# A change to a kernel

A Trainium2 kernel in raw Bass. Each change is traced through the code before it is run; then its result is given, and at the end why.

## The inputs

From the reference program:

~~~python
D_MODEL = 1024
BATCH = 1
SEQ = 256
DEPTH = 2
N_MIXERS = 2
D_PLE = 256
D_FF = 2816
RMS_EPS = 1e-6
SSD_EXPAND = 2
SSD_D_INNER = SSD_EXPAND * D_MODEL
SSD_HEAD_DIM = 64
SSD_HEADS = SSD_D_INNER // SSD_HEAD_DIM
SSD_GROUPS = 8
SSD_D_STATE = 128
SSD_CONV = 5
SSD_CHUNK = 128
SSD_BC = SSD_GROUPS * SSD_D_STATE
SSD_CONV_DIM = SSD_D_INNER + 4 * SSD_BC
SSD_IN_DIM = SSD_D_INNER + SSD_CONV_DIM + 2 * SSD_HEADS
GRID_W = 64
NA_HEAD_DIM = 64
NA_HEADS = D_MODEL // NA_HEAD_DIM
NA_WIN_ROWS = 8
NA_WIN_COLS = 16
NA_QBLOCK_COLS = 16
NA_KBLOCK_COLS = NA_QBLOCK_COLS + NA_WIN_COLS
NA_RPB_ROWS = 2 * NA_WIN_ROWS - 1
NA_RPB_COLS = 2 * NA_WIN_COLS - 1
N_SSD_LAYERS = (DEPTH + 1) // 2
N_NA_LAYERS = DEPTH // 2
DEPTH_2 = 1
HEAD_DIM = 64
N_HEADS_SB = 8
N_HEADS_FOX = 8
N_HEADS_MOBA = 8
BRANCH_WIDTH = 8 * HEAD_DIM
N_BRANCH = 3
D_FF_2 = 4 * D_MODEL
Q_BLOCK = 128
MOBA_BLOCK = 256
MOBA_TOPK = 3
MOBA_Q_CHUNK = 32
NEG_INF = -1e30
FORGET_BIAS_INIT = 2.0
def setup_inputs(seed=0):
    out = dict(first_inputs(seed))
    for name, value in second_inputs(seed + 1).items():
        if name != "x":
            out[name + "_2"] = value
    return out
def setup_inputs(seed=0):
    import zlib
    import numpy as np
    out = dict(_drawn_inputs(seed))
    spreads = {}
    factors = {'ffn1_norm': 4.668,
     'ffn2_norm': 7.13,
     'ple_norm': 27.648,
     'ple_post_norm': 21.557,
     'ssd_d': 7.285,
     'ssd_norm': 4.05,
     'na_q_norm': 24.889,
     'na_k_norm': 28.426,
     'na_rpb': 64.0,
     'norm_mix_2': 7.272,
     'norm_mlp_2': 17.704,
     'norm_final_2': 7.432,
     'b_forget_2': 2.8}
    for name, (base, spread) in spreads.items():
        noise = np.random.default_rng([zlib.crc32(name.encode()), seed]).standard_normal(out[name].shape)
        drawn = base * np.exp(spread * noise) if base else spread * noise
        out[name] = __import__('jax').numpy.asarray(drawn.astype(out[name].dtype))
    for name, factor in factors.items():
        out[name] = (out[name] * factor).astype(out[name].dtype)
    return out
~~~

## The kernel

This version passes the check below. Parts that the changes do not touch are left out, as marked.

~~~python
from contextlib import ExitStack
import numpy as np
import concourse.bass as bass
from concourse import mybir
F32 = mybir.dt.float32
F32R = mybir.dt.float32r
ALU = mybir.AluOpType
ACT = mybir.ActivationFunctionType
AX = mybir.AxisListType.X
P = 128
D = 1024
EPS = 1e-6
BIG = 1e30
# ... lines 14 to 19 stand in the diff
C_CM = C_REL + 384
C_NA = C_CM + 128
# ... lines 22 to 57 left out
GROUPS = {
    "t_sums": "cum cumT dtm fcum fgm", "t_scores": "nscore tscore", "t_turned": "npT tturn xT", "t_values": "values tval",
    "a_gates": "aexp dtabs dtexp dtln lnd ct fabs fexp fln", "a_exp": "nexp texp sexp", "a_turned": "pt s2",
    "a_softplus": "spabs spexp spln", "a_split": "oThi oShi mixhi m_hi pThi", "a_nonlinear": "relu ftmp sig psig",
# ... lines 62 to 68 stand in the diff
    def __init__(self, sems, known):
        self.sems, self.known = sems, known
        self.noted, self.count = {}, {}
    def sig(self, name, *key, by=1):
        sem = SEMAPHORE.get(name, name)
        self.count[sem] = self.count.get(sem, 0) + by
        self.noted[(name,) + key] = self.count[sem]
        return self.sems[sem], by
    def at(self, name, *key):
        return SEMAPHORE.get(name, name), self.known[(name,) + key] if self.known else 0
class Lane:
    def __init__(self, e, sems):
        self.e, self.sems, self.met, self.n, self.ready = e, sems, {}, 0, 0
    def wait_ge(self, name, value):
        if self.met.get(name, 0) < value:
            self.e.wait_ge(self.sems[name], value)
            self.met[name] = value
# ... lines 86 to 92 left out
        self.make, self.held = make, {}
# ... lines 94 to 97 left out
def f(x):
    return x.bitcast(F32)
def flat(x):
    return x.rearrange("p a b -> p (a b)")
def wsrc(w, k0, nk, c0, nc_):
# ... lines 103 to 112 stand in the diff
        for c in range(11):
            if extra is not None and c in (0, 2):
# ... lines 115 to 124 stand in the diff
                p.add(("pgate", i, c, k), [wsrc(dr["ple_w_gate"][i], 4 * k, 4, c * 512, 512)], 4, 512)
    ffn(0, dr["ffn1_w_gu"][0], dr["ffn1_w_down"][0])
    w = dr["ssd_w_in"][0]
    p.add(("dt",), [wsrc(w, 0, 8, 8192, 64)], 8, 64)
    for label in SSD_TILES:
# ... lines 130 to 165 left out
    for c in range(2):
        for y in range(8):
            p.add(("mdown", c, y), [wsrc(dr["w_down_2"][0], 4 * y, 4, c * 512, 512)], 4, 512)
    return p
SSD_TILES = [label for g in range(7) for label in (("z", g), ("x", g), ("bc", g, 0), ("bc", g, 1))]
# ... lines 171 to 176 stand in the diff
QUARTERS = ((0, 0), (0, 1), (1, 0), (1, 1))
QK_COL = (0, 1536, 3080)
GCOL = [PR_N, PR_N + 8, PR_N + 16, PR_N + 24, PR_N + 32, PR_N + 40, PR_N + 48, PR_N + 56, PR_MIX2, PR_MLP2]
def part(label, t, c, nco=2):
# ... lines 181 to 183 left out
        self.ids, self.i, self.held = ids, 0, set()
    def take(self):
        while True:
            b = self.ids[self.i % len(self.ids)]
            self.i += 1
            if b not in self.held:
                self.held.add(b)
                return b
# ... lines 192 to 198 left out
    for what, x in uses:
# ... lines 200 to 234 left out
    for what, m in three_steps():
# ... lines 236 to 253 left out
        elif what in ("logs", "sums"):
# ... lines 255 to 258 left out
def half(label, t):
    return (("w_rel",) if t else ("half",)) + label
# ... lines 261 to 271 left out
def programs(dr, mem, banks, plan, ev):
    sig, at = ev.sig, ev.at
# ... lines 274 to 278 left out
    U, LO, SU, SL, NLO = (cst[:, x:x + P] for x in (C_U, C_LO, C_SU, C_SL, C_NLO))
# ... lines 280 to 293 stand in the diff
    diag = mem["s1"][:, 0, 0:256]
# ... lines 295 to 309 left out
    def named(label):
        return ("w_rel",) + label
    def chunk(c):
        return slice(c * 512, (c + 1) * 512)
# ... lines 314 to 321 left out
    xTs, gate, bcs, yhl = mem["xTs"], mem["gate"], mem["bc"], mem["yhl"]
# ... lines 323 to 350 left out
    def itself(g, t):
        F0, B1, _, _ = weights(g)
# ... lines 353 to 355 left out
    def across(g, d):
        F0, B1, _, _ = weights(g)
# ... lines 358 to 362 left out
    def ends_of(x):
        ap = list(x.ap)
        return bass.AP(x.tensor, x.offset, [list(ap[0]), [256, 2], [1, P]])
    def sync(S):
        e = S.e
# ... lines 368 to 382 stand in the diff
                S.wait_ge(*at("y", 7))
            e.dma_start(mem["pT"][:, :, :], dr["pT"][i]).then_inc(*sig("d_pt", i, by=16))
# ... lines 385 to 391 stand in the diff
        def begin(n, i):
            ks = OPENING[n][i]
            k, z = ks[0], ks[-1] + 1
            slot = wview("raw", n)
            for c, src in enumerate(plan.tiles[n][0]):
                e.dma_start(slot[:, k:z, 256 * c:256 * c + 256], src[:, k:z, :]).then_inc(*sig(f"d_k{n}{i}", by=16))
        def residual(t, c):
            e.dma_start(h[:, t, chunk(c)], xsrc[:, t, chunk(c)]).then_inc(*sig(f"d_x{t}{c}", by=16))
# ... lines 400 to 402 left out
        residual(0, 1)
        residual(1, 1)
# ... lines 405 to 416 stand in the diff
        for t in range(2):
            for c in range(2):
                S.wait_ge(*at("out", t, c))
                e.dma_start(outd[:, t, chunk(c)], xn[:, t, chunk(c)]).then_inc(*sig("d_out", t, c, by=16))
        S.wait_ge(*at("d_out", 1, 1))
        e.nop()
    def tensor(T):
        empties = {}
        def mm(out, lhsT, rhs, start, stop, skip=False):
            return T.e.matmul(out, lhsT, rhs, start=start, stop=stop, skip_group_check=skip)
        def tr(out, in_):
            return T.e.transpose(out, in_, ident)
        def clear(*bs):
            for b in bs:
                if b in empties:
                    T.wait_ge(*at(*empties[b]))
        def take(*label):
            n = T.n
            T.n += 1
# ... lines 436 to 442 stand in the diff
                mm(out, hi[:, k, j:j + P], rhi[:, k, :], k == 0, False)
                mm(out, hi[:, k, j:j + P], rlo[:, k, :], False, False)
                last = mm(out, lo[:, k, j:j + P], rhi[:, k, :], False, k == nk - 1)
            return last
        def tokmajor(outs, hi, lo, xhi, xlo, k0, nk, first, final, xw=None):
            for k in range(nk):
                for t in range(2):
                    xh, xl = (x[:, k0 + k, t * P:(t + 1) * P] for x in (xhi, xlo))
# ... lines 451 to 460 left out
                    for o, z in cols:
                        last = mm(o, xl, hi[:, k, z], False, final and k == nk - 1)
            return last
        def turn(r, t, c):
            b = turn_bank(r, t, c)
            clear(b)
            T.wait_ge(*at("d_c"))
            T.wait_ge(*at("h", r, t, c) if r else at(f"d_x{t}{c}"))
            for i in range(4):
                turned = tr(banks[b][:, i * P:(i + 1) * P], h[:, t, c * 512 + i * P:c * 512 + (i + 1) * P])
            turned.then_inc(*sig("turn", r, t, c))
            empties[b] = ("hTlo", r, t, 4 * c + 3)
        def token_block(la, lb, bs, xhi, xlo, xw=None, between=None):
# ... lines 474 to 477 left out
        def token_half(x, label, bs, xhi, xlo, xw=None):
# ... lines 479 to 494 left out
        def first_block(r, la, lb, bs, late=True):
# ... lines 496 to 511 left out
        def opening_block(la, lb, bs):
# ... lines 513 to 518 left out
            for x, label in enumerate((la, lb)):
# ... lines 520 to 523 left out
                hi, lo = wview("whi", n), wview("wlo", n)
                for k in range(4):
# ... lines 526 to 528 left out
                    for t in range(2):
                        xh, xl = (y[:, 4 * x + k, t * P:(t + 1) * P] for y in (hThi, hTlo))
                        T.wait_ge(*at("hThi", 0, t, 4 * x + k))
                        T.wait_ge(*at("w_hi", n, k))
                        mm(banks[bs[t]], xh, hi[:, k, :], x + k == 0, False)
                        T.wait_ge(*at("hTlo", 0, t, 4 * x + k))
                        mm(banks[bs[t]], xl, hi[:, k, :], False, False)
                        T.wait_ge(*at("w_lo", n, k))
# ... lines 537 to 543 stand in the diff
                held.append((label, hi, lo, k0))
                k0 += hi.shape[1]
            for t in range(2):
                for i, (label, hi, lo, kk) in enumerate(held):
                    nk = hi.shape[1]
                    for k in range(nk):
                        xh, xl = (y[:, kk + k, t * P:(t + 1) * P] for y in (xhi, xlo))
# ... lines 551 to 558 stand in the diff
                        last.then_inc(*sig(*half(label, 0)))
        acc0 = [[banks[2 * t + c] for c in range(2)] for t in range(2)]
        def residual_in(r, c, bs):
            for t in range(2):
                empties[bs[t]] = ("h", r, t, c)
        def down(name, xhi, xlo, tiles, r, turn_last):
            for c in range(2):
                bs = ACC[c]
                clear(*bs)
                for y in range(tiles - 2):
                    label = name + (c, y)
                    hi, lo = take(*label)
                    tokmajor([[banks[b]] for b in bs], hi, lo, xhi, xlo, 4 * y, 4, y == 0, False).then_inc(*sig(*named(label)))
# ... lines 572 to 582 stand in the diff
            def turn_a(c):
                b = 4 + c % 2
                clear(b)
                for j in range(2):
                    for t in range(2):
                        T.wait_ge(*at("fa", i, c, t))
# ... lines 589 to 591 left out
            for c in range(11):
# ... lines 593 to 597 left out
                elif c == 0:
                    first_block(r, la, lb, pair(c), r != 2)
                else:
# ... lines 601 to 607 stand in the diff
                for t in range(2):
                    b = 4 + t
                    clear(b)
# ... lines 611 to 624 left out
        def ple_first(i, c, between=None):
            label = ("pproj", i, c)
            hi, lo = take(*label)
# ... lines 628 to 950 left out
                half_tile("qkv", 2, x, 0)
                half_tile("qkv", 2, x, 1)
            transposes(0, 0, (4, 5))
            half_tile("qkv", 4, 0, 0)
            half_tile("qkv", 4, 0, 1)
            half_tile("qkv", 4, 1, 0)
            transposes(1, 0, (6, 7))
            half_tile("qkv", 4, 1, 1)
            scores(0)
            half_tile("qkv", 1, 0, 0)
            half_tile("qkv", 1, 0, 1)
            scores(1)
            half_tile("qkv", 1, 1, 0)
            turn_p(0)
            half_tile("qkv", 1, 1, 1)
            values(0)
            scores(2)
            half_tile("qkv", 3, 0, 0)
            turn_p(1)
            half_tile("qkv", 3, 0, 1)
            values(1)
            scores(3)
            half_tile("qkv", 3, 1, 0)
            turn_p(2)
            turned(0)
            half_tile("qkv", 3, 1, 1)
            values(2)
            half_tile("qkv", 5, 0, 0)
            turn_p(3)
            half_tile("qkv", 5, 0, 1)
            values(3)
            half_tile("qkv", 5, 1, 0)
            turned(1)
            half_tile("qkv", 5, 1, 1)
# ... lines 985 to 1066 left out
            def sums():
                b = thbank["sums"]
                clear(b)
                T.wait_ge(*at("lsg"))
                mm(banks[b][:, 0:8], U, lsg[:, 0, :], True, True)
                mm(banks[b][:, 8:16], U, lsg[:, 1, :], True, False)
                mm(banks[b][:, 8:16], one.to_broadcast([P, P]), lsg[:, 0, :], False, True).then_inc(*sig("fcum"))
                empties[b] = ("cq",)
# ... lines 1075 to 1190 left out
    def scalar(A):
# ... lines 1192 to 1194 left out
        def copy(out, in_, **kw):
            return e.activation(out, in_, ACT.Identity, **kw)
        def ahead(m):
# ... lines 1198 to 1207 stand in the diff
            n = A.n
            A.n += 1
            if tile[label] != n:
                raise ValueError(label)
            ahead(n + NSPL - hold)
        def square(r, t, c):
            if r == 0:
                A.wait_ge(*at(f"d_x{t}{c}"))
            else:
                A.wait_ge(*at("h", r, t, c))
            if r == 2:
                A.wait_ge(*at("xnT", 1, 3))
            act(xn[:, t, chunk(c)], h[:, t, chunk(c)], ACT.Square, scale=1.0 / 32,
                accum_out=ss[:, 2 * t + c:2 * t + c + 1]).then_inc(*sig("sq", r, t, c))
        def high(r, t, c):
            A.wait_ge(*at("turn", r, t, c))
            A.wait_ge(*at("d_p"))
            for i in range(4):
                k = 4 * c + i
                copy(turned_into(r)[0][:, k, t * P:(t + 1) * P], banks[turn_bank(r, t, c)][:, i * P:(i + 1) * P],
                     scale=prm[:, GCOL[r] + k:GCOL[r] + k + 1]).then_inc(*sig("hThi", r, t, k))
        def early_quarters(r):
            high(r, 0, 0)
            high(r, 1, 0)
        def early_squares(r):
            square(r, 0, 0)
            square(r, 1, 0)
        def late_quarters(r):
            high(r, 0, 1)
            square(r, 0, 1)
            square(r, 1, 1)
            high(r, 1, 1)
# ... lines 1240 to 1268 stand in the diff
                    ple_after(extra, 1)
                take("up", i, c, 0)
# ... lines 1271 to 1275 left out
                for t in range(2):
                    A.wait_ge(*at(*half(("up", i, c, 1), t)))
                    A.wait_ge(*at("rs", r, t))
# ... lines 1279 to 1286 stand in the diff
                    A.wait_ge(*at("turn_m", c, t))
                    copy(mem["mThi"][:, 4 * c:4 * c + 4, t * P:(t + 1) * P], split4(banks[4 + t])).then_inc(*sig("mThi", c, t))
# ... lines 1289 to 1555 left out
        def three():
# ... lines 1557 to 1634 left out
            for br in range(3):
                for c in range(2):
# ... lines 1637 to 1641 left out
                    for q in (0, 1):
                        if br == 2:
                            m = 2 * c + q
                            A.wait_ge(*at("mixed", 2, m))
                            copy(flat(mem["mixhi"][:, 2 * m:2 * m + 2, :]), flat(mix[:, 2 * m:2 * m + 2, :])).then_inc(*sig("mixhi", m))
            for c, k in QUARTERS:
                take("out3", c, k)
                if c == 1 and k == 0:
                    early_quarters(9)
                    early_squares(9)
# ... lines 1652 to 1658 stand in the diff
        e.dma_start(h[:, 0, chunk(0)], xsrc[:, 0, chunk(0)]).then_inc(*sig("d_x00", by=16))
        e.dma_start(prm[:, :], dr["prm"]).then_inc(*sig("d_p", by=16))
        e.dma_start(h[:, 1, chunk(0)], xsrc[:, 1, chunk(0)]).then_inc(*sig("d_x10", by=16))
        def begin(n, i):
            for k in OPENING[n][i]:
                A.wait_ge(*at(f"d_k{n}{i}"))
                copy(wview("whi", n)[:, k, :], wview("raw", n)[:, k, :]).then_inc(*sig("w_hi", n, k))
# ... lines 1666 to 1694 left out
    def vector(V):
        e = V.e
        def tt(out, a, b, op):
            return e.tensor_tensor(out, a, b, op)
        def stt(out, a, s, b, op0, op1):
            return e.scalar_tensor_tensor(out, a, s, b, op0, op1)
        def ahead(m):
# ... lines 1702 to 1711 stand in the diff
            V.n += 1
            if tile[label] != n:
                raise ValueError(label)
            ahead(n + NSPL - hold)
        def mean_square(r, t):
            V.wait_ge(*at("sq", r, t, 1))
            e.tensor_scalar(ms[:, t:t + 1], ss[:, 2 * t:2 * t + 1], ss[:, 2 * t + 1:2 * t + 2], EPS, ALU.add, ALU.add).then_inc(*sig("ms", r, t))
        def low(r, t, c):
            V.wait_ge(*at("hThi", r, t, 4 * c + 3))
            for i in range(4):
                k = 4 * c + i
                hi, lo = (x[:, k, t * P:(t + 1) * P] for x in turned_into(r))
                stt(lo, banks[turn_bank(r, t, c)][:, i * P:(i + 1) * P], prm[:, GCOL[r] + k:GCOL[r] + k + 1], f(hi), ALU.mult, ALU.subtract).then_inc(*sig("hTlo", r, t, k))
        def early_quarters(r):
            low(r, 0, 0)
            low(r, 1, 0)
        def late_quarters(r):
            low(r, 0, 1)
            mean_square(r, 0)
            mean_square(r, 1)
            low(r, 1, 1)
        def residual(r, t, c, event, b, scalar):
            V.wait_ge(*at(*event))
            stt(h[:, t, chunk(c)], banks[b], scalar, h[:, t, chunk(c)], ALU.mult, ALU.add).then_inc(*sig("h", r, t, c))
        def scaled(t):
            V.wait_ge(*at("rs", 1, t))
            for c in range(2):
                e.tensor_scalar(xn[:, t, chunk(c)], h[:, t, chunk(c)], rstd(1, t), None, ALU.mult).then_inc(*sig("xn", 1, t, c))
        def down(name, tiles, r, scalars):
            for c in range(2):
                for y in range(tiles):
                    if c and y == 0:
                        for t in range(2):
                            residual(r, t, 0, half(name + (0, tiles - 1), t), ACC[0][t], scalars[t])
                    if c == 0 or y < tiles - 1:
# ... lines 1747 to 1775 stand in the diff
                    ple_after(extra, 1)
                take("up", i, c, 0)
# ... lines 1778 to 1782 left out
                for t in range(2):
                    V.wait_ge(*at("ftmp", i, c, t))
# ... lines 1785 to 1792 stand in the diff
                    V.wait_ge(*at("mThi", c, t))
                    dst = (slice(None), slice(4 * c, 4 * c + 4), slice(t * P, (t + 1) * P))
                    tt(mem["mTlo"][dst], split4(banks[4 + t]), f(mem["mThi"][dst]), ALU.subtract).then_inc(*sig("mTlo", c, t))
# ... lines 1796 to 2172 left out
                    e.tensor_copy(cq[:, :, :], split3(banks[thbank["sums"]][:, 0:16])).then_inc(*sig("cq"))
# ... lines 2174 to 2233 left out
        for t in range(2):
            V.wait_ge(*at("rs", 10, t))
            V.wait_ge(*at("d_row", 2))
            for c in range(2):
                stt(xn[:, t, chunk(c)], h[:, t, chunk(c)], rstd(10, t), mem["row"][:, chunk(c)], ALU.mult, ALU.mult).then_inc(*sig("out", t, c))
    def gpsimd(G):
# ... lines 2240 to 2254 stand in the diff
                G.wait_ge(*at("d_c"))
                tt(rstd(r, t), ms[:, t:t + 1], minus_half[:, t:t + 1], ALU.pow).then_inc(*sig("rs", r, t))
        def ple_rstd(i):
            for t in range(2):
                G.wait_ge(*at("pms", i, t))
                tt(st[:, 14 + t:15 + t], st[:, 12 + t:13 + t], minus_half[:, t:t + 1], ALU.pow).then_inc(*sig("prs", i, t))
# ... lines 2261 to 2270 left out
        def natt():
            def roots(i):
                c6 = NA_CHUNKS[i]
                which, c = c6 // 2, c6 % 2
                for t in range(2):
                    slot = 2 * which + t
# ... lines 2277 to 2301 left out
            bias(7)
# ... lines 2303 to 2325 stand in the diff
        rstds(9)
        rstds(10)
    return dict(S=sync, T=tensor, A=scalar, V=vector, G=gpsimd)
def layout(nc):
    at = [16512]
    mem = {}
    def put(name, shape, dt=F32, offset=None):
        size = int(np.prod(shape[1:])) * 4
        o = at[0] if offset is None else offset
        mem[name] = nc.alloc_sbuf_tensor_at(name, list(shape), dt, offset=o)
        if offset is None:
            at[0] += (size + 63) // 64 * 64
        return o + (size + 63) // 64 * 64
# ... lines 2339 to 2345 left out
    hT0 = at[0]
    put("hThi", [P, 8, 256], F32R)
    put("hTlo", [P, 8, 256], F32R)
    a0 = at[0]
# ... lines 2350 to 2354 left out
    def phase(*items):
# ... lines 2356 to 2359 left out
            raise ValueError(f"{items[-1][0]} ends at {o}")
# ... lines 2361 to 2366 stand in the diff
    put("fm", [P, 2, 512], F32, z + 72 * 1024)
    phase(("xTs", [P, 16, 256]), ("gate", [P, 16, 256]), ("bc", [P, 8, 4, 256]))
# ... lines 2369 to 2395 left out
    mem = layout(nc)
    with ExitStack() as ctx:
        banks = [ctx.enter_context(nc.psum_tensor(f"bank{i}", [P, 512], F32))[:, :] for i in range(8)]
        sems = Names(lambda name: ctx.enter_context(nc.semaphore("s_" + name)))
        plan = plan_of(dr)
# ... lines 2401 to 2409 left out
            engines["S"](Lane(e, sems))
        @block.scalar
        def _(e):
            engines["A"](Lane(e, sems))
        @block.vector
        def _(e):
            engines["V"](Lane(e, sems))
        @block.gpsimd
        def _(e):
            engines["G"](Lane(e, sems))
        @block.tensor
        def _(e):
            engines["T"](Lane(e, sems))
# ... lines 2423 to 2429 left out
def kernel(**inputs):
# ... lines 2431 to 2446 left out
    for name, v in arrays.items():
        ins["in_" + name] = v
        dr[name] = nc.dram_tensor("in_" + name, v.shape, F32, kind="ExternalInput").ap()
    dr["cum"] = nc.dram_tensor("cum", (4, 32, P), F32, kind="Internal").ap()
    dr["out"] = nc.dram_tensor("out_0", (1, 256, D), F32, kind="ExternalOutput").ap()
# ... lines 2452 to 2454 left out
~~~

## The check

Each version is built for the chip and then run in the instruction-level simulator with its race detector on. The run must end, and the outputs must be finite and agree with the reference within bounds. A version can fail by a data race, a semaphore race, a deadlock, NaN or inf, wrong values, a read of memory that it has not written, or a refusal by the build. The simulator fills memory that was never written with NaN and refuses most reads of bytes that still belong to an earlier tile.

## Change 1, to the kernel above

~~~diff
--- before.py
+++ after.py
@@ -14,6 +14,7 @@
 TOP = 3e38
 NRAW, NSPL = 4, 3
 TILE = 2048
+PAIRS = 7
 C_ID, C_HALF = 0, 128
 C_U, C_LO, C_SU, C_SL, C_NLO = (130 + 128 * i for i in range(5))
 C_REL = 770
@@ -62,7 +63,8 @@
     "v_gates": "fgT dtT zs dt dta dtadd dtpos nml later fgadd lsg cq yms qgain pms", "v_max": "nmax tmax", "v_recip": "nrec trec",
     "v_weights": "nnorm tfin", "v_logits": "tadd", "v_split": "oSlo oTlo mixlo m_lo pTlo", "v_qstat": "qss qms",
     "v_mix": "lifted mixed", "g_rstd": "rs prs qrs yrs", "t_products": "cbf cbb", "t_outputs": "y yrow", "v_weigh": "wmul wsum least",
-    "a_weigh": "exps", "v_outputs": "yev yg yTlo", "a_outputs": "yThi ysq",
+    "a_weigh": "exps", "v_outputs": "yev yg yTlo", "a_outputs": "yThi ysq", "g_differences": "dpair droot dsum",
+    "g_sums": "tfirst tsecond tsum", "g_merged": "h12 h22", "v_merged": "h11 um wm h21 h22p h12p",
 }
 SEMAPHORE = {name: group for group, names in GROUPS.items() for name in names.split()}
 class Events:
@@ -103,10 +105,14 @@
     return w[k0 * P:(k0 + nk) * P, c0:c0 + nc_].rearrange("(k p) c -> p k c", p=P)
 class Plan:
     def __init__(self):
-        self.tiles, self.index = [], {}
+        self.tiles, self.index, self.raws, self.raw_of = [], {}, [], {}
     def add(self, label, pieces, a, b):
-        self.index[label] = len(self.tiles)
+        n = len(self.tiles)
+        self.index[label] = n
         self.tiles.append((pieces, a, b))
+        if pieces:
+            self.raw_of[n] = len(self.raws)
+            self.raws.append(n)
 def plan_of(dr):
     p = Plan()
     def ffn(i, up, down, extra=None):
@@ -115,10 +121,18 @@
                 p.add(("pproj", extra, c // 2), [wsrc(dr["ple_w_proj"][extra], 0, 2, c * 256, 512)], 2, 512)
             for k in range(2):
                 p.add(("up", i, c, k), [wsrc(up, 4 * k, 4, x * 2816 + c * 256, 256) for x in range(2)], 4, 512)
-        for c in range(2):
-            for y in range(6):
-                nk = min(4, 22 - 4 * y)
-                p.add(("down", i, c, y), [wsrc(down, 4 * y, nk, c * 512, 512)], nk, 512)
+        def rest(c, y):
+            k0, nk = REST[c, y]
+            p.add(("down", i, c, y), [wsrc(down, k0, nk, c * 512, 512)], nk, 512)
+        rest(0, 0)
+        for j in range(PAIRS):
+            p.add(("paired", i, j), [wsrc(down, 2 * j, 2, 512, 512), wsrc(down, 2 * j, 2, 0, 512)], 2, 1024)
+            p.add(("mixed", i, j), None, 4, 512)
+            if j == 1:
+                rest(1, 0)
+        rest(0, 1)
+        rest(1, 1)
+        rest(1, 2)
     def ple(i):
         for c in range(2):
             for k in range(2):
@@ -171,6 +185,7 @@
 SSD_TILES += [("x", 7), ("bc", 7, 0), ("bc", 7, 1), ("z", 7)]
 OPENING = (((0,), (1,), (2, 3)), ((0, 1), (2, 3)))
 PREP = (8, 16, 24)
+REST = {(0, 0): (14, 4), (0, 1): (18, 4), (1, 0): (14, 2), (1, 1): (16, 4), (1, 2): (20, 2)}
 HALVES = 2 * len(PREP) + 2
 NA_CHUNKS = (0, 2, 4, 1, 3, 5)
 NA_OUT = ((0, 0), (1, 0), (0, 1), (1, 1))
@@ -280,14 +295,26 @@
     ss, ms, rs = st[:, 0:4], st[:, 4:6], st[:, 6:8]
     tile = plan.index
     nabank, thbank = na_banks(), three_banks()
-    pool_tiles = set()
     def wview(name, n):
         _, a, b = plan.tiles[n]
-        slots = NRAW if name == "raw" else NSPL
-        return mem[name][:, n % slots, 0:a * b].rearrange("p (a b) -> p a b", a=a)
-    def wflat(name, n, slots):
+        slot = plan.raw_of[n] % NRAW if name == "raw" else n % NSPL
+        return mem[name][:, slot, 0:a * b].rearrange("p (a b) -> p a b", a=a)
+    labels = list(plan.index)
+    def columns_of_tile(n):
         _, a, b = plan.tiles[n]
-        return mem[name][:, n % slots, 0:a * b]
+        return slice(512 if labels[n][0] == "paired" else 0, a * b)
+    def wsplit(name, n):
+        return mem[name][:, n % NSPL, columns_of_tile(n)]
+    def wsource(n):
+        if labels[n][0] == "mixed":
+            return mem[f"ts{labels[n][2] % 3}"][:, :]
+        return mem["raw"][:, plan.raw_of[n] % NRAW, columns_of_tile(n)]
+    def landed(n):
+        if labels[n][0] == "mixed":
+            return at("tsum", *labels[n][1:])
+        return at(f"d_w{plan.raw_of[n] % NRAW}", n)
+    def dTlo(c):
+        return mem["dTloA"][:, c, :, :] if c < 5 else mem["dTloB"][:, c - 5, :, :]
     def rstd(r, t):
         return st[:, 33 + 2 * (r % 2) + t:34 + 2 * (r % 2) + t]
     rsb = hwb[:, 0:256]
@@ -368,15 +395,18 @@
         xsrc = dr["x"].rearrange("a (t p) d -> p (a t) d", p=P)
         def load(n):
             pieces, a, b = plan.tiles[n]
-            slot = wflat("raw", n, NRAW).rearrange("p (a b) -> p a b", a=a)
-            if n >= NRAW:
-                last = (n - NRAW,) if n - NRAW > 1 else (n - NRAW, 3)
+            q, slot = plan.raw_of[n], wview("raw", n)
+            if q >= NRAW:
+                m = plan.raws[q - NRAW]
+                last = (m,) if m > 1 else (m, 3)
                 S.wait_ge(*at("w_hi", *last))
-                S.wait_ge(*at("w_lo" if n - NRAW not in pool_tiles else "w_lo_p", *last))
+                S.wait_ge(*at("w_lo", *last))
+                if labels[m][0] == "paired":
+                    S.wait_ge(*at("tsum", *labels[m][1:]))
             c = 0
             for src in pieces:
                 wd = src.shape[2]
-                e.dma_start(slot[:, :, c:c + wd], src).then_inc(*sig(f"d_w{n % NRAW}", n, by=16))
+                e.dma_start(slot[:, :, c:c + wd], src).then_inc(*sig(f"d_w{q % NRAW}", n, by=16))
                 c += wd
         def pos(i):
             if i == 0:
@@ -385,7 +415,7 @@
             e.dma_start(mem["row"][:, :], dr["ple_post_norm"][i:i + 1, :].partition_broadcast(P)).then_inc(*sig("d_row", i, by=16))
         def table():
             rp = dr["rpb"]
-            S.wait_ge(*at("h", 4, 1, 1))
+            S.wait_ge(*at("w_rel", "mixed", 2, PAIRS - 1))
             for y in range(2):
                 src = bass.AP(rp.tensor, 464 - 249 - 15 - (4 - y) * 31, [[1, 64], [465, 16], [1, 250]])
                 e.dma_start(mem["tb"][64 * y:64 * y + 64, :, 0:250], src).then_inc(*sig("d_tb", y, by=16))
@@ -405,12 +435,11 @@
         begin(1, 0)
         begin(1, 1)
         e.dma_start(cst[:, 130:NCST], dr["cst"][:, 130:NCST]).then_inc(*sig("d_c2", by=16))
-        for n in range(2, len(plan.tiles)):
+        for n in plan.raws[2:]:
             if n == tile["yout", 7] + 5:
                 pos(0)
-            if n == tile["up", 2, 0, 0] + 8:
+            if n == tile["qkv", NA_CHUNKS[1], 0]:
                 table()
-            if n == tile["down", 2, 0, 0]:
                 pos(1)
             load(n)
         outd = dr["out"].rearrange("a (t p) d -> p (a t) d", p=P)
@@ -436,7 +465,7 @@
             if tile[label] != n:
                 raise ValueError(label)
             T.wait_ge(*at("w_hi", n))
-            T.wait_ge(*at("w_lo_p" if n in pool_tiles else "w_lo", n))
+            T.wait_ge(*at("w_lo", n))
             return wview("whi", n), wview("wlo", n)
         def featmajor(out, hi, lo, j, rhi, rlo, nk=8):
             for k in range(nk):
@@ -537,7 +566,7 @@
                         last = mm(banks[bs[t]], xh, lo[:, k, :], False, 4 * x + k == 7)
                         if k == 3 and (t or x):
                             last.then_inc(*sig(*(half(label, t) if x else named(label))))
-        def closing_block(labels, bs, xhi, xlo, first, between=None):
+        def closing_block(labels, bs, xhi, xlo, first):
             held, k0 = [], first
             for label in labels:
                 hi, lo = take(*label)
@@ -551,8 +580,6 @@
                         mm(banks[bs[t]], xh, hi[:, k, :], kk + k == 0, False)
                         mm(banks[bs[t]], xh, lo[:, k, :], False, False)
                         last = mm(banks[bs[t]], xl, hi[:, k, :], False, kk + k + 1 == k0)
-                        if between and t and i == 0 and k == 1:
-                            between()
                     if t:
                         last.then_inc(*sig(*named(label)))
                     elif i == len(held) - 1:
@@ -572,11 +599,7 @@
                     if y == 0:
                         if c == 0:
                             turn_last()
-                        elif r < 10:
-                            turn(r, 0, 0)
-                            turn(r, 1, 0)
-                closing_block([name + (c, tiles - 2), name + (c, tiles - 1)], bs, xhi, xlo, 4 * (tiles - 2),
-                              (lambda: turn(1, 0, 1)) if c and r == 1 else None)
+                closing_block([name + (c, tiles - 2), name + (c, tiles - 1)], bs, xhi, xlo, 4 * (tiles - 2))
                 residual_in(r, c, bs)
         def ffn(i, r, extra=None):
             fa, aThi, aTlo = mem["fa"], mem["aThi"], mem["aTlo"]
@@ -601,7 +624,74 @@
                     token_block(la, lb, pair(c), hThi, hTlo, None, lambda: turn_a(c - 1))
                 for t in range(2):
                     empties[pair(c)[t]] = ("fa", i, c, t)
-            down(("down", i), aThi, aTlo, 6, r + 1, lambda: turn_a(10))
+            mixed_down(i, r + 1, lambda: turn_a(10))
+        def mixed_down(i, r, turn_last):
+            aThi, aTlo, dThi = mem["aThi"], mem["aTlo"], mem["dThi"]
+            tok = (slice(0, P), slice(P, 256))
+            def block_of(k, t):
+                return aThi[:, k, tok[t]], aTlo[:, k, tok[t]]
+            def difference(j, x):
+                return dThi[:, j, x, :], dTlo(j)[:, x, :]
+            def three_products(b, stationary, hi, lo, start, stop):
+                xh, xl = stationary
+                mm(banks[b], xh, hi, start, False)
+                mm(banks[b], xh, lo, False, False)
+                return mm(banks[b], xl, hi, False, stop)
+            def rest(c, y, bs, starts):
+                k0, nk = REST[c, y]
+                label = ("down", i, c, y)
+                hi, lo = take(*label)
+                T.wait_ge(*at("aTlo", i, (k0 + nk - 1) // 2))
+                for k in range(nk):
+                    for t in range(2):
+                        last = three_products(bs[t], block_of(k0 + k, t), hi[:, k, :], lo[:, k, :], starts[t] and k == 0, False)
+                last.then_inc(*sig(*named(label)))
+            def seven(j):
+                first, final = j == 0, j == PAIRS - 1
+                hi, lo = take("paired", i, j)
+                T.wait_ge(*at("aTlo", i, j))
+                T.wait_ge(*at("dTlo", i, j))
+                three_products(0, block_of(2 * j, 0), hi[:, 0, 512:1024], lo[:, 0, 512:1024], first, final)
+                three_products(2, difference(j, 2), hi[:, 1, 0:512], lo[:, 1, 0:512], first, False)
+                three_products(6, block_of(2 * j + 1, 0), hi[:, 1, 512:1024], lo[:, 1, 512:1024], False, False).then_inc(
+                    *sig("w_rel", "paired", i, j))
+                hi, lo = take("mixed", i, j)
+                if first:
+                    clear(4)
+                three_products(4, difference(j, 0), hi[:, 0, :], lo[:, 0, :], first, final)
+                three_products(5, block_of(2 * j, 1), hi[:, 1, :], lo[:, 1, :], first, final)
+                three_products(1, difference(j, 1), hi[:, 2, :], lo[:, 2, :], first, final)
+                three_products(7, block_of(2 * j + 1, 1), hi[:, 3, :], lo[:, 3, :], False, False).then_inc(*sig("w_rel", "mixed", i, j))
+            clear(6, 7)
+            rest(0, 0, (6, 7), (True, True))
+            turn_last()
+            clear(0, 1, 2, 3, 5)
+            for j in range(PAIRS):
+                seven(j)
+                if j == 1:
+                    rest(1, 0, (2, 3), (False, True))
+            for b, event in ((0, "um"), (1, "um"), (4, "h12p"), (5, "wm")):
+                empties[b] = (event, i)
+            closing_block([("down", i, 0, 1)], (6, 7), aThi, aTlo, REST[0, 1][0])
+            residual_in(r, 0, (6, 7))
+            held, k0 = [], REST[1, 1][0]
+            for y in (1, 2):
+                hi, lo = take("down", i, 1, y)
+                held += [(hi[:, k, :], lo[:, k, :], y) for k in range(REST[1, y][1])]
+            T.wait_ge(*at("aTlo", i, 10))
+            for t in range(2):
+                for k, (hi, lo, y) in enumerate(held):
+                    last = three_products(2 + t, block_of(k0 + k, t), hi, lo, False, k == len(held) - 1)
+                    if t == 0 and k == 2:
+                        turn(r, 0, 0)
+                    if t == 0 and k == 3:
+                        turn(r, 1, 0)
+                    if t and r == 1 and k == 1:
+                        turn(1, 0, 1)
+                    if t and k == REST[1, 1][1] - 1:
+                        last.then_inc(*sig(*named(("down", i, 1, 1))))
+                last.then_inc(*sig(*half(("down", i, 1, 2), t)))
+            residual_in(r, 1, (2, 3))
         def mlp():
             fa, aThi, aTlo = mem["fm"], mem["mThi"], mem["mTlo"]
             def turn_a(c):
@@ -1198,10 +1288,10 @@
             while A.ready < min(m, len(plan.tiles)):
                 n = A.ready
                 A.ready += 1
-                A.wait_ge(*at(f"d_w{n % NRAW}", n))
+                A.wait_ge(*landed(n))
                 if n >= NSPL:
-                    A.wait_ge(*at(*named(plan_labels[n - NSPL])))
-                copy(wflat("whi", n, NSPL), wflat("raw", n, NRAW)).then_inc(*sig("w_hi", n))
+                    A.wait_ge(*at(*named(labels[n - NSPL])))
+                copy(wsplit("whi", n), wsource(n)).then_inc(*sig("w_hi", n))
         split4 = lambda x: x.rearrange("p (a b) -> p a b", a=4)
         split2 = lambda x: x.rearrange("p (a b) -> p a b", a=2)
         def take(*label, hold=0):
@@ -1240,29 +1330,54 @@
         def down(name, tiles, r):
             for c in range(2):
                 for y in range(tiles):
-                    if r == 1 and c and y == tiles - 1:
-                        square(1, 0, 1)
-                        high(1, 0, 1)
                     take(*name, c, y)
                     if c and y == 1:
-                        if r != 10:
-                            early_quarters(r)
                         early_squares(r)
                     if c == 0 and y == 0:
                         yield
-            if r == 10:
-                square(r, 0, 1)
-                square(r, 1, 1)
-            elif r == 1:
-                square(1, 1, 1)
-                high(1, 1, 1)
-            else:
-                late_quarters(r)
+            square(r, 0, 1)
+            square(r, 1, 1)
         def ffn(i, r, extra=None):
             fa, aThi = mem["fa"], mem["aThi"]
             def high_a(c):
                 A.wait_ge(*at("turn_a", i, c))
-                copy(flat(aThi[:, 2 * c:2 * c + 2, :]), banks[4 + c % 2]).then_inc(*sig("aThi", i, c))
+                b = banks[4 + c % 2]
+                if c >= PAIRS:
+                    copy(flat(aThi[:, 2 * c:2 * c + 2, :]), b).then_inc(*sig("aThi", i, c))
+                    return
+                if c >= 2:
+                    A.wait_ge(*at("dsum", i, c - 2))
+                copy(mem["araw"][:, c % 2, :], b).then_inc(*sig("araw", i, c))
+                copy(aThi[:, 2 * c, 0:P], b[:, 0:P])
+                copy(aThi[:, 2 * c + 1, :], b[:, 256:512]).then_inc(*sig("aThi", i, c))
+            def high_d(c):
+                A.wait_ge(*at("dsum", i, c))
+                d = mem["dsum"][:, c % 2, :]
+                copy(aThi[:, 2 * c, P:256], d[:, 0:P])
+                copy(flat(mem["dThi"][:, c, :, :]), d[:, P:512]).then_inc(*sig("dThi", i, c))
+            def mixed_down(r):
+                take("down", i, 0, 0)
+                high_a(10)
+                for j in range(PAIRS):
+                    take("paired", i, j)
+                    take("mixed", i, j)
+                    if j == 1:
+                        take("down", i, 1, 0)
+                A.wait_ge(*at("w_rel", "paired", i, PAIRS - 1))
+                copy(flat(mem["ftmp"][:, :, :]), banks[0], scale=0.5).then_inc(*sig("root", i))
+                take("down", i, 0, 1)
+                take("down", i, 1, 1)
+                early_quarters(r)
+                early_squares(r)
+                if r == 1:
+                    square(1, 0, 1)
+                    high(1, 0, 1)
+                take("down", i, 1, 2)
+                if r == 1:
+                    square(1, 1, 1)
+                    high(1, 1, 1)
+                else:
+                    late_quarters(r)
             for c in range(11):
                 if extra is not None and c == 2:
                     take("pproj", extra, 1)
@@ -1279,8 +1394,9 @@
                     if c:
                         A.wait_ge(*at("fa", i, c - 1, t))
                     act(mem["ftmp"][:, t, :], bank_half(pair(c)[t], 0), ACT.Silu, scale=rstd(r, t)).then_inc(*sig("ftmp", i, c, t))
-            for _ in down(("down", i), 6, r + 1):
-                high_a(10)
+                if 1 <= c <= PAIRS:
+                    high_d(c - 1)
+            mixed_down(r + 1)
         def mlp():
             def high_a(c):
                 for t in range(2):
@@ -1652,7 +1768,6 @@
             late_quarters(9)
         def oT(i):
             return mem["oT"][:, i, :]
-        plan_labels = list(plan.index)
         e.preload_act_table_set("silu_and_others")
         e.dma_start(cst[:, 0:130], dr["cst"][:, 0:130]).then_inc(*sig("d_c", by=16))
         xsrc = dr["x"].rearrange("a (t p) d -> p (a t) d", p=P)
@@ -1702,10 +1817,8 @@
             while V.ready < min(m, len(plan.tiles)):
                 n = V.ready
                 V.ready += 1
-                if n in pool_tiles:
-                    continue
                 V.wait_ge(*at("w_hi", n))
-                tt(wflat("wlo", n, NSPL), wflat("raw", n, NRAW), f(wflat("whi", n, NSPL)), ALU.subtract).then_inc(*sig("w_lo", n))
+                tt(wsplit("wlo", n), wsource(n), f(wsplit("whi", n)), ALU.subtract).then_inc(*sig("w_lo", n))
         split4 = lambda x: x.rearrange("p (a b) -> p a b", a=4)
         def take(*label, hold=0):
             n = V.n
@@ -1747,29 +1860,68 @@
                         take(*name, c, y)
                     if c == 0 and y == 0:
                         yield
-                    if c and y == 1 and r != 10:
-                        early_quarters(r)
             for t in range(2):
                 residual(r, t, 1, half(name + (1, tiles - 1), t), ACC[1][t], scalars[t])
-                if r == 10:
-                    mean_square(10, t)
-                if r == 1 and t == 0:
-                    low(1, 0, 1)
-                    mean_square(1, 0)
-            if r == 1:
-                scaled(0)
+                mean_square(10, t)
             take(*name, 1, tiles - 1)
-            if r == 1:
-                mean_square(1, 1)
-                low(1, 1, 1)
-                scaled(1)
-            elif r != 10:
-                late_quarters(r)
         def ffn(i, r, extra=None):
             fa, aThi, aTlo = mem["fa"], mem["aThi"], mem["aTlo"]
             def low_a(c):
                 V.wait_ge(*at("aThi", i, c))
-                tt(flat(aTlo[:, 2 * c:2 * c + 2, :]), banks[4 + c % 2], f(flat(aThi[:, 2 * c:2 * c + 2, :])), ALU.subtract).then_inc(*sig("aTlo", i, c))
+                b = banks[4 + c % 2]
+                if c >= PAIRS:
+                    tt(flat(aTlo[:, 2 * c:2 * c + 2, :]), b, f(flat(aThi[:, 2 * c:2 * c + 2, :])), ALU.subtract).then_inc(*sig("aTlo", i, c))
+                    return
+                tt(aTlo[:, 2 * c, 0:P], b[:, 0:P], f(aThi[:, 2 * c, 0:P]), ALU.subtract)
+                tt(aTlo[:, 2 * c + 1, :], b[:, 256:512], f(aThi[:, 2 * c + 1, :]), ALU.subtract).then_inc(*sig("aTlo", i, c))
+            def low_d(c):
+                V.wait_ge(*at("dThi", i, c))
+                d = mem["dsum"][:, c % 2, :]
+                tt(aTlo[:, 2 * c, P:256], d[:, 0:P], f(aThi[:, 2 * c, P:256]), ALU.subtract)
+                tt(flat(dTlo(c)), d[:, P:512], f(flat(mem["dThi"][:, c, :, :])), ALU.subtract).then_inc(*sig("dTlo", i, c))
+            def merged():
+                um, wm = flat(mem["ftmp"][:, :, :]), flat(fa[:, :, :])
+                V.wait_ge(*at("w_rel", "paired", i, PAIRS - 1))
+                stt(h[:, 0, chunk(0)], banks[0], 0.5, h[:, 0, chunk(0)], ALU.mult, ALU.add).then_inc(*sig("h11", i))
+                V.wait_ge(*at("w_rel", "mixed", i, PAIRS - 1))
+                V.wait_ge(*at("root", i))
+                stt(um, banks[1], 0.5, um, ALU.mult, ALU.subtract).then_inc(*sig("um", i))
+                stt(h[:, 0, chunk(1)], banks[4], 0.5, h[:, 0, chunk(1)], ALU.mult, ALU.add).then_inc(*sig("h12p", i))
+                V.wait_ge(*at("um", i))
+                stt(wm, banks[5], 0.5, um, ALU.mult, ALU.add).then_inc(*sig("wm", i))
+                stt(h[:, 1, chunk(1)], banks[4], 0.5, h[:, 1, chunk(1)], ALU.mult, ALU.add).then_inc(*sig("h22p", i))
+                V.wait_ge(*at("wm", i))
+                tt(h[:, 1, chunk(0)], h[:, 1, chunk(0)], wm, ALU.subtract).then_inc(*sig("h21", i))
+            def mixed_down(r):
+                take("down", i, 0, 0)
+                low_a(10)
+                for j in range(PAIRS):
+                    take("paired", i, j)
+                    take("mixed", i, j)
+                    if j == 1:
+                        take("down", i, 1, 0)
+                merged()
+                take("down", i, 0, 1)
+                V.wait_ge(*at("h21", i))
+                for t in range(2):
+                    residual(r, t, 0, half(("down", i, 0, 1), t), 6 + t, 0.5)
+                take("down", i, 1, 1)
+                early_quarters(r)
+                V.wait_ge(*at("h22", i))
+                for t in range(2):
+                    residual(r, t, 1, half(("down", i, 1, 2), t), 2 + t, 0.5)
+                    if r == 1 and t == 0:
+                        low(1, 0, 1)
+                        mean_square(1, 0)
+                if r == 1:
+                    scaled(0)
+                take("down", i, 1, 2)
+                if r == 1:
+                    mean_square(1, 1)
+                    low(1, 1, 1)
+                    scaled(1)
+                else:
+                    late_quarters(r)
             for c in range(11):
                 if extra is not None and c == 2:
                     take("pproj", extra, 1)
@@ -1785,8 +1937,9 @@
                     if c:
                         V.wait_ge(*at("turn_a", i, c - 1))
                     stt(fa[:, t, :], bank_half(pair(c)[t], 1), rstd(r, t), mem["ftmp"][:, t, :], ALU.mult, ALU.mult).then_inc(*sig("fa", i, c, t))
-            for _ in down(("down", i), 6, r + 1, (0.5, 0.5)):
-                low_a(10)
+                if 1 <= c <= PAIRS:
+                    low_d(c - 1)
+            mixed_down(r + 1)
         def mlp():
             def low_a(c):
                 for t in range(2):
@@ -2240,15 +2393,6 @@
         e = G.e
         def tt(out, a, b, op):
             return e.tensor_tensor(out, a, b, op)
-        def ahead(m):
-            while G.ready < min(m, len(plan.tiles)):
-                n = G.ready
-                G.ready += 1
-                if n in pool_tiles:
-                    G.wait_ge(*at("w_hi", n))
-                    tt(wflat("wlo", n, NSPL), wflat("raw", n, NRAW), f(wflat("whi", n, NSPL)), ALU.subtract).then_inc(*sig("w_lo_p", n))
-        def take(*label):
-            ahead(tile[label] + NSPL)
         def rstds(r):
             for t in range(2):
                 G.wait_ge(*at("ms", r, t))
@@ -2303,23 +2447,64 @@
             roots(4)
         def three():
             for what, n in three_steps():
-                if what == "gate" and n % 2 == 0:
-                    take("gate", n // 2)
-                elif what == "keep" and n in (3, 7):
+                if what == "keep" and n in (3, 7):
                     br = n // 4
                     G.wait_ge(*at("oShi", br))
                     tt(flat(mem["oS"][:, 2 * br + 1, :, :]), flat(mem["oT"][:, br * 4:br * 4 + 4, :]), f(flat(mem["oS"][:, 2 * br, :, :])),
                        ALU.subtract).then_inc(*sig("oSlo_p", br))
+        def differences(i, c):
+            a, d = mem["araw"][:, c % 2, :], mem["dsum"][:, c % 2, :]
+            pairs = lambda x: x.rearrange("p (x c) -> p x c", x=2)
+            outer = bass.AP(a.tensor, a.offset, [list(list(a.ap)[0]), [384, 2], [1, P]])
+            G.wait_ge(*at("araw", i, c))
+            if c >= 2:
+                G.wait_ge(*at("dTlo", i, c - 2))
+            tt(pairs(d[:, 0:256]), a[:, P:256].unsqueeze(1).to_broadcast([P, 2, P]), outer, ALU.subtract).then_inc(*sig("dpair", i, c))
+            G.wait_ge(*at("dpair", i, c))
+            tt(d[:, 256:384], a[:, 384:512], d[:, 0:P], ALU.subtract).then_inc(*sig("droot", i, c))
+            G.wait_ge(*at("droot", i, c))
+            tt(d[:, 384:512], a[:, 256:384], d[:, 256:384], ALU.subtract).then_inc(*sig("dsum", i, c))
+        def sums(i, j):
+            n = tile["paired", i, j]
+            w, o = mem["raw"][:, plan.raw_of[n] % NRAW, :], mem[f"ts{j % 3}"][:, :]
+            halves = lambda x: x.rearrange("p (x c) -> p x c", x=2)
+            G.wait_ge(*landed(n))
+            if j >= 3:
+                G.wait_ge(*at("w_lo", tile["mixed", i, j - 3]))
+            elif j:
+                G.wait_ge(*at("w_rel", "up", i, 10, 1))
+            else:
+                G.wait_ge(*at("dTlo", i, PAIRS - 1))
+            tt(halves(o[:, 0:1024]), halves(w[:, 512:1536]), w[:, 0:512].unsqueeze(1).to_broadcast([P, 2, 512]), ALU.add).then_inc(*sig("tfirst", i, j))
+            G.wait_ge(*at("tfirst", i, j))
+            tt(o[:, 1024:1536], o[:, 0:512], w[:, 1024:1536], ALU.add).then_inc(*sig("tsecond", i, j))
+            G.wait_ge(*at("tsecond", i, j))
+            tt(o[:, 1536:2048], o[:, 1024:1536], w[:, 1536:2048], ALU.add).then_inc(*sig("tsum", i, j))
+        def ffn(i, extra=None):
+            for c in range(PAIRS):
+                differences(i, c)
+                if c == 2 and extra is not None:
+                    ple_rstd(extra)
+            for j in range(PAIRS):
+                sums(i, j)
+            G.wait_ge(*at("h12p", i))
+            tt(h[:, 0, chunk(1)], h[:, 0, chunk(1)], flat(mem["ftmp"][:, :, :]), ALU.add).then_inc(*sig("h12", i))
+            G.wait_ge(*at("wm", i))
+            G.wait_ge(*at("h22p", i))
+            tt(h[:, 1, chunk(1)], h[:, 1, chunk(1)], flat(mem["fa"][:, :, :]), ALU.add).then_inc(*sig("h22", i))
         rstds(0)
+        ffn(0)
         rstds(1)
         ssd()
         rstds(2)
-        ple_rstd(0)
-        for r in (3, 4, 5):
-            rstds(r)
+        ffn(1, 0)
+        rstds(3)
+        rstds(4)
+        ffn(2)
+        rstds(5)
         natt()
         rstds(6)
-        ple_rstd(1)
+        ffn(3, 1)
         rstds(7)
         rstds(8)
         three()
@@ -2361,6 +2546,14 @@
         return o
     phase(("aThi", [P, 22, 256], F32R), ("aTlo", [P, 22, 256], F32R), ("ftmp", [P, 2, 256]), ("fa", [P, 2, 256]), ("pp", [P, 2, D]),
           ("sg", [P, 2, D]), ("xn", [P, 2, D]), ("pT", [P, 2, 256]), ("pThi", [P, 2, 256], F32R), ("pTlo", [P, 2, 256], F32R))
+    put("araw", [P, 2, 512], F32, z + 64 * 1024)
+    put("dsum", [P, 2, 512], F32, z + 68 * 1024)
+    put("ts0", [P, TILE], F32, z + 64 * 1024)
+    put("ts1", [P, TILE], F32, hT0)
+    put("ts2", [P, TILE], F32, hT0 + 8 * 1024)
+    put("dThi", [P, PAIRS, 3, P], F32R, a0)
+    put("dTloA", [P, 5, 3, P], F32R, z + 56 * 1024)
+    put("dTloB", [P, PAIRS - 5, 3, P], F32R, z + 72 * 1024)
     put("rThi", [P, 8, 256], F32R, z + 48 * 1024)
     put("rTlo", [P, 8, 256], F32R, z + 56 * 1024)
     phase(("mThi", [P, 32, 256], F32R), ("mTlo", [P, 32, 256], F32R))
~~~

### Trace

1. The diff in order, without judgement.
- `PAIRS = 7`, new semaphore groups, and a `Plan` with `raws`/`raw_of`.
- `ffn` down tiles become `paired`, `mixed` (no DMA) and `rest`.
- `wview`, `wsplit`, `wsource` and `landed` change; `pool_tiles` goes.
- Sync: a `tsum` wait, and moved `table` and `pos(1)`.
- Tensor: `mixed_down` on banks 0-7.
- Scalar: `araw`, `aThi`, `dThi`, `root`.
- Vector: `dTlo`, `merged`.
- Gpsimd: `differences`, `sums`, `h12`, `h22`.
- Layout: aliases `araw`, `dsum`, `ts0-2`, `dThi`, `dTloA/B`.

2. Is the seven-product algebra right? Call an `araw` slot A11 (0:128), A21 (128:256), A12 (256:384), A22 (384:512). `outer` has step 384, so it reads A11 and A22. This gives d0=A21-A11, d1=A21-A22, d2=A22-d0, d3=A12-d2. The paired DMA puts the 512.. columns first, so raw holds B12, B11, B22, B21. The sums are o0=B11+B12, o1=B22+B12, o2=o0+B22, o3=o2+B21.

3. The banks hold: 0=A11·B11, 2=d3·B22, 6=A12·B21, 4=d1·o0, 5=d0·o1, 1=d2·o2, 7=A22·o3. With U=bank1-bank0:
- U+bank4+bank2 = A11B12+A12B22.
- U+bank4+bank5 = A21B12+A22B22.
- bank7-(U+bank5) = A21B11+A22B21.
- bank0+bank6 is the first block.
`merged`, gpsimd's `h12` and `h22` and the residuals together apply exactly these, each with 0.5. Values close.

4. Is K covered? Pairs take k 0..13. `REST` takes 14..17 and 18..21 for c=0, and 14,15, 16..19 and 20,21 for c=1. Total 22 each.

5. Accumulation starts: banks 6,7 start in `rest(0, 0, ...)`, and `seven` passes False there. Bank 2 starts at j=0, so `rest(1,0)` passes False for it; bank 3 starts there. Banks 0,1,4,5 start at j=0. Later closers use start False, since `kk + k` is 18 or more, and stop at 21. No bank is restarted halfway.

6. Split tiles: `wsplit` for paired fills 512:2048. Tensor reads `hi[:,0,512:1024]`, `hi[:,1,0:512]` and `hi[:,1,512:1024]`, flat 512:2048. Nothing reads the unwritten 0:512. For mixed, `w_hi` waits `tsum`, and V waits `w_hi`, which carries gpsimd's write of `ts`.

7. Can a raw slot be refilled too early? The fourth raw later waits `w_hi`, `w_lo`, and for paired tiles also `tsum`, gpsimd's last read. Each slot has its own DMA semaphore and the next load is gated, so no other increment meets the wait.

8. `ts` slots: j=0 waits `dTlo(i,6)`, covering `araw` and `dsum`, which share bytes z+64K..72K with `ts0`. j=1,2 wait `w_rel` of `up(i,10,1)`, the last reader of `hThi`/`hTlo`. j=3..6 wait V's `w_lo` of mixed j-3, itself after A's read. Later writes of `xn` and `hThi` by squares and quarters wait on `h` or `turn`, which follow V's splits. Closed.

9. `araw`/`dsum` double buffers: c=0,1 are free. At c=2 A waits `dsum(0)`; gpsimd waits `araw(2)` and `dTlo(0)`. V's `dTlo(0)` follows A's `dThi(0)`. The last, c=6, is the same. The dependent gpsimd steps wait `dpair` and `droot`, meeting the Trainium skill's GPSIMD page on Pool instructions not being a barrier.

10. Deadlock at the start of down? The c=10 takes reach mixed 0 by `down(0,0)`; it needs `tsum(0)`, which needs `dTlo(6)` from loop c=7. Mixed 1 needs `up(10,1)` released and paired 0 used; tensor reaches paired 0 after `turn_a(10)`, whose `fa` does not wait for mixed 1. `clear(4)` waits V's `low_a(10)`, reached after a split A already made. No cycle. `ple_rstd` now follows `differences(2)`, which needs `araw(2)` from about loop c=3. Whether `prs` is wanted earlier is in omitted lines.

11. Deadlock at the end? `turn(r,0,0)` inside the t=0 loop waits `h(r,0,0)`, made from bank 6 whose `half` signal came earlier. `turn(1,0,1)` at t=1, k=1 waits `h(1,0,1)`, whose `half` is signalled after the t=0 loop. V waits `h22`, and gpsimd waits only `h12p`, `wm` and `h22p`, all earlier in V. Closed.

12. Is bank 4 freed early? `empties[4]` is `h12p`, though `h22p` reads bank 4 later. Tensor then writes only 6,7 and 2,3 until a `turn`, which waits `h(r,0,0)`. V issues that after waiting `h21`, behind `h22p`. The looser label closes.

13. Merge hazards: `wm` waits `um`; `h21` waits `wm`; the residuals wait `h21` and `h22`. A's `root` overwrites `ftmp` after paired 6 completes, and V's last `fa` lies before that. V overwrites `fa` after `turn_a(10)` read it.

14. Bank 0 has two readers. A's `copy(flat(mem["ftmp"][:, :, :]), banks[0], scale=0.5)` and V's `stt(h[:, 0, chunk(0)], banks[0], ...)` both wait only paired 6; `root` is waited on by V afterwards. No semaphore orders these reads. The skill's PSUM page counts two engines reading one bank and quadrant at once as a collision, so this is a real exposure.

15. Timing of step 14: `take("mixed", i, 6)` reaches tile `down(1,1)`, whose A split waits paired 6. After that split A goes to `root`, 512 elements. V begins its own 2048-element subtraction of the same tile, about 2.3 µs by the skill's fp32 two-tensor figure, before it can read bank 0. A needs well under 1 µs, so the reads should not overlap. They are also read against read, with no byte changed.

16. Moved DMAs: `table` and `pos(1)` now follow `w_rel` of mixed(2,6), the last read of `dTloB`, which shares bytes with `pT`. `dTloA` lies on `sg`: pair 0 covers row 0, columns 0:384, at loop c=1. Its ple users, and what lies under `dThi` at `a0`, are in omitted lines.

17. Weighing. Algebra, starts, slots and signals close. The riskiest new access is the bank 0 read pair, separated in time by V's split rather than by a wait. A detector that orders every bank access would report it; one that looks for a write among the accesses, or for actual overlap, would not. The omitted lines carry some further risk. The forecast leans to a pass, with a bank conflict as the main alternative.

Verdict before the run: it passes the check (chance of passing: 63 in 100).

### Result

The version failed with a data race.

~~~text
PsumBankConflict: PSUM bank conflict (core 0): DVE READ(bank0) and the earlier Activation READ(bank0) both use PSUM bank 0, partitions 0-31, and nothing orders them: the earlier instruction is Activation instruction #135 and engine DVE is only synchronized with Activation instructions through #134.
Prior Instruction I-1420 : ACT Activation out=[dt.float32@ftmp_64_set:[[512, 128], [1, 512]]] in=[dt.float32@bank0_set:[[512, 128], [1, 512]], 0, 0.5, 0] func=ActivationFunctionType.Identity  update:S[s_root]++1
Current Instruction I-3948 : DVE TensorScalarPtr wait:S[s_w_rel]>=37 out=[dt.float32@h_55_set:[[2048, 128], [1, 512]]] in=[dt.float32@bank0_set:[[512, 128], [1, 512]], 0.5, dt.float32@h_55_set:[[2048, 128], [1, 512]]] op0=AluOpType.mult reverse0=False op1=AluOpType.add reverse1=False apply_transpose=False is_tensor_scalar_addr=False is_scalar_tensor_tensor=True is_tensor_tensor_scan=False negate_second_output=False  update:S[s_v_merged]++1
~~~

## Trying a fix

Step 14 found this fault. Activation instruction #135 is the `root` copy of bank 0, and the DVE instruction behind `s_w_rel`>=37 is the `h11` read; DVE is synchronized only through #134. The existing `root` wait has to precede `h11`.

~~~diff
--- before.py
+++ after.py
@@ -1883,7 +1883,7 @@
                 um, wm = flat(mem["ftmp"][:, :, :]), flat(fa[:, :, :])
                 V.wait_ge(*at("w_rel", "paired", i, PAIRS - 1))
+                V.wait_ge(*at("root", i))
                 stt(h[:, 0, chunk(0)], banks[0], 0.5, h[:, 0, chunk(0)], ALU.mult, ALU.add).then_inc(*sig("h11", i))
                 V.wait_ge(*at("w_rel", "mixed", i, PAIRS - 1))
-                V.wait_ge(*at("root", i))
                 stt(um, banks[1], 0.5, um, ALU.mult, ALU.subtract).then_inc(*sig("um", i))
                 stt(h[:, 0, chunk(1)], banks[4], 0.5, h[:, 0, chunk(1)], ALU.mult, ALU.add).then_inc(*sig("h12p", i))
~~~

The wait orders both readers of bank 0, and `um` still releases the bank after both. `root` itself needs paired 6 and earlier splits, none of which needs `h11`, so no cycle appears. Counts and space stay as they were. The remaining risk is a second fault hidden by this one, most likely where `dTloA` and `dTloB` lie on `sg`, `pT` and `pThi`, whose users are partly left out. A pass is more likely than not. Chance of passing: 77 in 100.

The patched version passed the check.

The pass confirms that the build accepts the moved wait and that no further race or deadlock shows; the patched version was not run on a chip. The patch cures the fault: the Vector read of bank 0 now follows the Activation copy. It takes back no part of the seven-product scheme. The second fault that the forecast feared under `dTloA` and `dTloB` did not appear.

## Why change 1 failed

The rule is that two engines may not use one PSUM bank and quadrant unless something orders them, reads against reads included. It is the check's rule, and the PSUM page reports that on the chip colliding reads mostly return wrong data and that the run ends with status 1004. The shared TensorE signal orders each reader behind the matmuls only. Before the change, the Vector engine's `residual` alone evacuated the down banks, so no second reader needed ordering.

The trace in hindsight. Step 14 holds. The error is in step 15, which let an estimated duration stand in for an order: "about 2.3 µs" against "well under 1 µs", so the reads "should not overlap". The check reports missing synchronization and does not weigh elapsed time, and no wait bounds how late the Activation engine may reach its copy.

Step 15's remark "with no byte changed" does not help either, since the page cited in step 14 says that colliding readers mostly get wrong data. Step 17 then left open whether a detector counts reads against reads. The printed order in `merged`, with the `root` wait two lines below the bank 0 read, decided the case before the run. Step 5 has a slip that does not bear on the fault: its reason, `kk + k` of 18 or more, holds for `closing_block` on c=0 only. The c=1 closer begins at k 16 and passes False for start outright.

To carry over. When a change makes two engines use the same quadrant of one PSUM bank after a shared TensorE signal, look for semaphore order between the two accesses, direct or through a chain of waits. Neither an estimated gap nor the fact that both only read closes the question.
